# A change to a kernel

A Trainium2 kernel in Tile. Each change is traced through the code before it is run; then its result is given, and at the end why.

## The inputs

From the reference program:

~~~python
D_MODEL = 1024
BATCH = 1
SEQ = 256
DEPTH = 4
N_MEM = 256
HEAD_DIM = 64
N_MIX_HEADS = 12
MIX_WIDTH = N_MIX_HEADS * HEAD_DIM
N_MEM_HEADS = 4
MEM_WIDTH = N_MEM_HEADS * HEAD_DIM
D_FF = 2816
CHUNK = 128
BLOCK_Q = 128
ROPE_THETA = 10000.0
DILATED_GROUPS = ((128, 1), (512, 4), (2048, 16))
HEADS_PER_DIL_GROUP = N_MIX_HEADS // len(DILATED_GROUPS)
DIL_OUT_WIDTH = HEADS_PER_DIL_GROUP * HEAD_DIM
RMS_EPS = 1e-6
LN_EPS = 1e-5
NEG_INF = -1e30
ATTN_SCALE = HEAD_DIM ** -0.5
MAX_POS_OFFSET = 1024
N_NORMS = 6
N_A = (DEPTH + 2) // 3
N_B = (DEPTH + 1) // 3
N_C = DEPTH // 3
A_IN = 2 * MIX_WIDTH + MEM_WIDTH
A_OUT = MIX_WIDTH + MEM_WIDTH
B_IN = 3 * MIX_WIDTH + MEM_WIDTH
B_OUT = DIL_OUT_WIDTH + MEM_WIDTH
C_IN = 3 * MIX_WIDTH + N_MIX_HEADS + MEM_WIDTH
C_OUT = MIX_WIDTH + MEM_WIDTH
kernel_name = 'hybrid_interleaved_gmlp_dilated_fox_macaron'
_drawn_inputs = setup_inputs
def setup_inputs(seed: int = 0) -> dict:
    key = jax.random.key(seed)
    ks = jax.random.split(key, 20)
    f32 = jnp.float32
    def dense(k, shape, fan_in):
        return jax.random.normal(k, shape, f32) * fan_in ** -0.5
    def gain(k, shape):
        return 1.0 + 0.02 * jax.random.normal(k, shape, f32)
    x = jax.random.normal(ks[0], (BATCH, SEQ, D_MODEL), f32)
    mem = jax.random.normal(ks[1], (BATCH, N_MEM, D_MODEL), f32)
    offset = jax.random.randint(ks[2], (BATCH, 1), 0, MAX_POS_OFFSET, dtype=jnp.int32)
    positions = (offset + jnp.arange(SEQ, dtype=jnp.int32)[None, :]).astype(jnp.int32)
    return {
        'x': x,
        'mem': mem,
        'positions': positions,
        'norm_g': gain(ks[3], (DEPTH, N_NORMS, D_MODEL)),
        'mem_norm_g': gain(ks[4], (DEPTH, D_MODEL)),
        'w_mem_kv': dense(ks[5], (DEPTH, D_MODEL, 2 * MEM_WIDTH), D_MODEL),
        'ffn_w_gate_up': dense(ks[6], (DEPTH, 2, D_MODEL, 2 * D_FF), D_MODEL),
        'ffn_w_down': dense(ks[7], (DEPTH, 2, D_FF, D_MODEL), D_FF),
        'a_w_in': dense(ks[8], (N_A, D_MODEL, A_IN), D_MODEL),
        'a_spatial_w': dense(ks[9], (N_A, N_MIX_HEADS, CHUNK, CHUNK), CHUNK),
        'a_spatial_b': gain(ks[10], (N_A, N_MIX_HEADS, CHUNK)),
        'a_v_norm_g': gain(ks[11], (N_A, MIX_WIDTH)),
        'a_w_out': dense(ks[12], (N_A, A_OUT, D_MODEL), A_OUT),
        'b_w_in': dense(ks[13], (N_B, D_MODEL, B_IN), D_MODEL),
        'b_w_out': dense(ks[14], (N_B, B_OUT, D_MODEL), B_OUT),
        'c_w_in': dense(ks[15], (N_C, D_MODEL, C_IN), D_MODEL),
        'c_forget_bias': jax.random.uniform(ks[16], (N_C, N_MIX_HEADS), f32, 1.0, 5.0),
        'c_w_out': dense(ks[17], (N_C, C_OUT, D_MODEL), C_OUT),
    }
def setup_inputs(seed=0):
    import zlib
    import numpy as np
    out = dict(_drawn_inputs(seed))
    spreads = {}
    factors = {'mem_norm_g': 7.029, 'a_spatial_b': 3.575, 'a_v_norm_g': 5.807}
    for name, (base, spread) in spreads.items():
        noise = np.random.default_rng([zlib.crc32(name.encode()), seed]).standard_normal(out[name].shape)
        drawn = base * np.exp(spread * noise) if base else spread * noise
        out[name] = __import__('jax').numpy.asarray(drawn.astype(out[name].dtype))
    for name, factor in factors.items():
        out[name] = (out[name] * factor).astype(out[name].dtype)
    return out
~~~

## The kernel

This version passes the check below. Parts that the changes do not touch are left out, as marked.

~~~python
from collections import deque
from contextlib import ExitStack
import numpy as np
import concourse.bass as bass
import concourse.tile as tile
from concourse import mybir
from concourse._compat import with_exitstack
F32 = mybir.dt.float32
F32R = mybir.dt.float32r
I32 = mybir.dt.int32
BF16 = mybir.dt.bfloat16
AF = mybir.ActivationFunctionType
ALU = mybir.AluOpType
AX = mybir.AxisListType
P = 128
SEQ = 256
D = 1024
KD = D // P
DFF = 2816
NF = DFF // P
DEPTH = 4
NH = 12
HD = 64
MIX = NH * HD
MEMW = 256
EPS = 1e-6
LN_EPS = 1e-5
BIG = 1e30
RING = 10
RAW = 3
HELD = 8
GRP = 4
def pairs(*cols):
    return tuple((c, c + P) for c in cols)
MIX_GROUPS = {
# ... lines 36 to 40 left out
MIX_COLS = {
# ... lines 42 to 45 left out
N_OUT = {0: 8, 1: 4, 2: 8}
SETS = 6
SEVEN = (2, 4)
FILL = {1: (2, 2), 3: (1, 1)}
QUADS = 8
# ... lines 51 to 53 left out
    def fill(n):
        nonlocal nd, order
        order += [("D", l, f, nd + i) for i in range(n)]
        nd += n
# ... lines 58 to 67 left out
def quads(l, f, s):
    return [("Q", l, f, s, q, h) for q in (0, 2, 1, 3) for h in range(2)]
def group_units(width):
    per = min(1024 // width, 8) if width != 384 else 2
    k = 0
    while k < KD:
        n = min(per, KD - k)
        yield k, n
        k += n
def group_width(rng):
    return sum(b - a for a, b in rng)
def mem_units(l):
    return [("K", l, 0), ("K", l, 1), ("V", l, 0), ("V", l, 1)]
# ... lines 81 to 97 left out
def load_order():
    order = []
    for key in plan():
        if key[0] != "S":
            order.append(key)
        elif key[4:] == (0, 0):
            order += quads(*key[1:4])
    return order
def unit_shape(key):
    if key[0] in ("g", "u", "e", "S", "Q"):
        return 2, 512
    if key[0] == "V":
        return 4, 256
    if key[0] == "R":
        return key[4], group_width(MIX_GROUPS[key[1] % 3][key[2]])
    if key[0] in ("C", "K"):
        return 8, 128
    return 1, 1024
# ... lines 116 to 118 left out
    def rows(w, k, n):
        return w[k * P:(k + n) * P].reshape(n, P, -1).transpose(1, 0, 2)
# ... lines 121 to 168 left out
class Trunk:
    def __init__(self, ctx, tc, io):
        self.ctx, self.tc, self.nc, self.io = ctx, tc, tc.nc, io
        pool = lambda name, bufs=1, **kw: ctx.enter_context(tc.tile_pool(name=name, bufs=bufs, **kw))
        self.const = pool("const")
        self.wp = pool("wp")
        self.main = pool("main")
        self.small = pool("small", 4)
        self.ps = pool("ps", space=bass.MemoryType.PSUM)
# ... lines 178 to 189 left out
        self.bg = deque()
# ... lines 191 to 193 left out
    def rot(self, *shape):
        t = self.ps.tile([P, 512], F32, tag="rot", name="rot", bufs=4)
        return t
    def acc(self):
        return self.ps.tile([P, 1024], F32, tag="acc", name="acc", bufs=2)
    def fetch(self, out, key):
        a, b = unit_shape(key)
        o = self.offs[key]
        self.nc.sync.dma_start(out=out, in_=self.io["w"][o:o + P * a * b].rearrange("(p n) -> p n", p=P))
    def load_next(self):
        if self.loaded == len(self.raw_order):
            return
        key = self.raw_order[self.loaded]
        a, b = unit_shape(key)
        t = self.wp.tile([P, 1024], F32, tag="raw", name="raw", bufs=RAW)
        self.fetch(t[:, :a * b], key)
        self.raws.append((t, a * b))
        self.loaded += 1
    def new_quad(self, fp, l, f, s):
        self.quad = [None] * 4
        self.quad_pool = fp
        self.quad_set = (l, f, s)
        self.quad_loads = deque(quads(l, f, s))
    def load_quad(self):
        key = self.quad_loads.popleft()
        q, h = key[4:]
        if h == 0:
            pool, tag = ((self.main, "rows"), (self.main, "mgh"), (self.main, "mgl"), (self.quad_pool, "q22"))[q]
            self.quad[q] = pool.tile([P, 2, 1024], F32, tag=tag, name="quad")
        self.fetch(self.quad[q][:, h, :], key)
    def quads_for(self, key):
        if self.quad is None or self.quad_set != key[1:4]:
            return None
        return max(0, len(self.quad_loads) - (QUADS - (2 * min(key[4], 3) + key[5] + 1)))
    def can_split(self):
        key = self.plan[self.split_n]
        return key[0] != "S" or self.quads_for(key) == 0
    def operand(self, op, h):
        b11, b12, b21, b22 = (t if t is None else t[:, h, :] for t in self.quad)
        add = lambda x, y: self.nc.vector.tensor_tensor(out=x, in0=x, in1=y, op=ALU.add)
        if op == 2:
            add(b11, b12)
        elif op == 3:
            add(b11, b22)
        elif op == 4:
            add(b12, b22)
        elif op == 5:
            add(b21, b11)
        return (b11, b21, b11, b11, b12, b21, b22)[op]
    def split_next(self):
        key = self.plan[self.split_n]
        hi = self.wp.tile([P, 1024], F32R, tag="hi", name="hi", bufs=RING)
        lo = self.wp.tile([P, 1024], F32R, tag="lo", name="lo", bufs=RING)
# ... lines 247 to 256 left out
    def pump(self, lag=1, most=2):
        while most and self.split_n < len(self.plan) and self.split_n < self.released + RING - lag and self.can_split():
            self.split_next()
            most -= 1
    def split(self, hi, lo, src):
        self.nc.scalar.activation(out=hi, in_=src, func=AF.Copy)
        self.nc.vector.tensor_tensor(out=lo, in0=src, in1=hi.bitcast(F32), op=ALU.subtract)
    def take(self, *key):
        assert self.plan[self.taken] == key, (self.plan[self.taken], key)
        while not self.ready:
            self.split_next()
        a, b = unit_shape(key)
        self.taken += 1
        return tuple(t[:, :a * b].rearrange("p (a b) -> p a b", a=a) for t in self.ready.popleft())
    def slot(self, free=0):
        self.released += free
        if self.quad_loads:
            self.load_quad()
        if self.bg:
            self.bg.popleft()()
        self.pump()
    def flush(self, n=0):
        while len(self.bg) > n:
            self.bg.popleft()()
    def mm3(self, out, a, b, start, stop):
        mm = self.nc.tensor.matmul
        mm(out, a[0], b[0], start=start, stop=False)
        mm(out, a[0], b[1], start=False, stop=False)
        mm(out, a[1], b[0], start=False, stop=stop)
    def rows_chunk(self, out, x, k, t, w, kk, start, stop):
        lh = tuple(v[:, k, t * P:(t + 1) * P] for v in x)
        self.mm3(out, lh, tuple(v[:, kk, :] for v in w), start, stop)
    def cols_unit(self, out, x, w):
        for k in range(KD):
            self.mm3(out, tuple(v[:, k, :] for v in w), tuple(v[:, k, :] for v in x), k == 0, k == KD - 1)
    def rsqrt(self, out, ss, eps_tile):
        g = self.nc.gpsimd
        g.tensor_tensor(out=out, in0=ss, in1=eps_tile, op=ALU.add)
        g.tensor_tensor(out=out, in0=out, in1=self.neghalf, op=ALU.pow)
    def gain(self, l, n, tag):
        t = self.main.tile([P, D], F32, tag=tag, name=tag)
        self.nc.sync.dma_start(out=t, in_=self.io["norm_g"][l, n].partition_broadcast(P))
        return t
    def ln_stages(self, st, t, ps, post_scale, post_eps, gpost, gpre):
# ... lines 301 to 303 left out
        junk = lambda: self.main.tile([P, D], BF16, tag="junk", name="junk")
        ss = self.small.tile([P, 1], F32, tag="ss", name="ss", bufs=8)
        r = self.small.tile([P, 1], F32, tag="r", name="r", bufs=8)
        ss2 = self.small.tile([P, 1], F32, tag="ss2", name="ss2", bufs=8)
        r2 = self.small.tile([P, 1], F32, tag="r2", name="r2")
        x = self.x[t]
        def rows():
            if st["rows"] is None:
                st["rows"] = self.main.tile([P, 2, D], F32, tag="rows", name="rows")
            return st["rows"][:, t, :]
        def s1():
            nc.scalar.activation(out=junk(), in_=ps, func=AF.Square, scale=post_scale, accum_out=ss)
            nc.vector.tensor_tensor(out=rows(), in0=ps, in1=gpost, op=ALU.mult)
            self.rsqrt(r, ss, post_eps)
        def s2():
            nc.vector.scalar_tensor_tensor(out=x, in0=rows(), scalar=r, in1=x, op0=ALU.mult, op1=ALU.add)
        def s3():
            nc.scalar.activation(out=junk(), in_=x, func=AF.Square, scale=1 / 32, accum_out=ss2)
            self.rsqrt(r2, ss2, self.eps1)
        def s4():
            nc.vector.scalar_tensor_tensor(out=rows(), in0=x, scalar=r2, in1=gpre, op0=ALU.mult, op1=ALU.mult)
        out = []
        if ps is not None:
# ... lines 327 to 330 left out
    def transpose_rows(self, rows, xt, t, n=KD, keep=None):
        nc = self.nc
        for k0 in range(0, n, 4):
            ps = self.rot()
            for k in range(k0, k0 + 4):
                nc.tensor.transpose(ps[:, (k - k0) * P:(k - k0 + 1) * P], rows[:, k * P:(k + 1) * P], self.ident)
            src = ps.rearrange("p (k t) -> p k t", k=4)
            self.split(xt[0][:, k0:k0 + 4, t * P:(t + 1) * P], xt[1][:, k0:k0 + 4, t * P:(t + 1) * P], src)
            if keep is not None:
                nc.scalar.activation(out=keep(t, k0 // 4), in_=ps, func=AF.Copy)
    def new_xt(self, a="xth", b="xtl"):
        return tuple(self.main.tile([P, KD, SEQ], F32R, tag=n, name=n) for n in (a, b))
    def boundary(self, ys, post, pre):
        st = {}
        gpost = None if post is None else post[0]
        scale, eps = (None, None) if post is None else post[1:]
        def turn(t):
            for stage in self.ln_stages(st, t, None if ys is None else ys[t], scale, eps, gpost, pre):
                stage()
        def trans(t, keep=None):
            if t == 0:
                self.xt = self.new_xt()
            self.transpose_rows(st["rows"][:, t, :], self.xt, t, keep=keep)
        self.trans = trans
        return turn
    def keep(self, t, half):
        self.xf[t, half] = self.main.tile([P, 512], F32, tag="snap", name="xf", bufs=4)
        return self.xf[t, half]
    def setup(self):
        nc, io, c = self.nc, self.io, self.const
        self.x = [c.tile([P, D], F32, name=f"x{t}") for t in range(2)]
        self.ident = c.tile([P, P], F32, name="ident")
        nc.sync.dma_start(out=self.x[0], in_=io["x"][:P, :])
        self.gpre = self.gain(0, 0, "gpre")
# ... lines 365 to 369 left out
        thin = c.tile([P, 96], F32, name="thin")
        self.neghalf, self.eps1, self.eps16 = (thin[:, i:i + 1] for i in range(3))
        self.r_mem = thin[:, 4:6]
        self.mg = thin[:, 8:8 + DEPTH * KD]
        nc.gpsimd.memset(self.neghalf, -0.5)
        nc.gpsimd.memset(self.eps1, EPS)
        nc.gpsimd.memset(self.eps16, 16 * EPS)
        turn = self.boundary(None, None, self.gpre)
        turn(0)
        self.trans(0, keep=self.keep)
        turn(1)
        self.pump(most=RING)
    def setup2(self, fp):
        nc, io, c = self.nc, self.io, self.const
        self.tri1 = c.tile([P, SEQ], F32, name="tri1")
        self.R = c.tile([P, SEQ], F32, name="R")
        def loads():
            nc.sync.dma_start(out=self.tri1, in_=io["tri1"])
            nc.sync.dma_start(out=self.mg, in_=io["mem_g"])
        def squares(t):
            m = self.main.tile([P, D], F32, tag="gpost", name="memrow")
            nc.sync.dma_start(out=m, in_=io["mem"][t * P:(t + 1) * P, :])
            ss = self.small.tile([P, 1], F32, tag="ss", name="ss", bufs=8)
            nc.scalar.activation(out=self.main.tile([P, D], BF16, tag="junk", name="junk"), in_=m, func=AF.Square,
                                 scale=1 / 32, accum_out=ss)
            self.rsqrt(self.r_mem[:, t:t + 1], ss, self.eps1)
        def inverse():
            ps = self.rot()
            for t in range(2):
                d = self.main.tile([P, SEQ], F32, tag="memraw", name="memf", bufs=2)
                nc.vector.tensor_scalar(out=d[:, :P], in0=self.ident, scalar1=self.r_mem[:, t:t + 1], scalar2=None,
                                        op0=ALU.mult)
                nc.tensor.matmul(ps[:, t * P:(t + 1) * P], self.tri1[:, P:2 * P], d[:, :P], start=True, stop=True)
            nc.vector.tensor_copy(out=self.R, in_=ps[:, :SEQ])
        return [loads, lambda: squares(0), lambda: squares(1), inverse]
    def rope_tables(self, fp):
        nc, io, c = self.nc, self.io, self.const
        self.cos = c.tile([P, 2, HD], F32, name="cos")
        self.sin = c.tile([P, 2, HD], F32, name="sin")
        H = HD // 2
        pi = self.small.tile([P, 2], I32, tag="mn", name="pi")
        rt = fp.tile([P, 256], F32, name="rt")
        pf = rt[:, 224:226]
        inv = rt[:, 192:192 + H]
        a, b, kt = (rt[:, 2 * H * i:2 * H * i + 2 * H].rearrange("p (t h) -> p t h", t=2) for i in range(3))
        parts = []
        rest = 2 * np.pi
        for bits in (8, 11, 11):
            e = np.floor(np.log2(rest)) + 1 - bits
            p = float(np.floor(rest * 2.0 ** -e) * 2.0 ** e)
            parts.append(p)
            rest -= p
        parts.append(float(np.float32(rest)))
        magic = 12582912.0
        lim = 3.1415925
        def angles():
            nc.sync.dma_start(out=pi, in_=io["pos"])
            nc.sync.dma_start(out=inv, in_=io["inv_freq"][0].partition_broadcast(P))
            nc.vector.tensor_copy(out=pf, in_=pi)
            for t in range(2):
                nc.vector.tensor_scalar(out=a[:, t], in0=inv, scalar1=pf[:, t:t + 1], scalar2=None, op0=ALU.mult)
        def reduce(dst, src, unit, shift):
            nc.vector.tensor_scalar(out=kt, in0=src, scalar1=float(np.float32(1 / (2 * np.pi * unit))),
                                    scalar2=shift, op0=ALU.mult, op1=ALU.add)
            nc.vector.tensor_scalar(out=kt, in0=kt, scalar1=magic, scalar2=None, op0=ALU.add)
            nc.vector.tensor_scalar(out=kt, in0=kt, scalar1=magic, scalar2=None, op0=ALU.subtract)
            for p in parts:
                nc.vector.scalar_tensor_tensor(out=dst, in0=kt, scalar=-p * unit, in1=src, op0=ALU.mult, op1=ALU.add)
                src = dst
        def table(tab, shift):
            if shift:
                nc.vector.tensor_scalar(out=b, in0=b, scalar1=float(np.float32(np.pi / 2)), scalar2=None, op0=ALU.add)
            nc.vector.tensor_scalar(out=b, in0=b, scalar1=lim, scalar2=-lim, op0=ALU.min, op1=ALU.max)
            nc.scalar.activation(out=tab[:, :, H:], in_=b, func=AF.Sin)
            nc.vector.tensor_scalar(out=tab[:, :, :H], in0=tab[:, :, H:], scalar1=1.0 if shift else -1.0, scalar2=None,
                                    op0=ALU.mult)
        return [angles, lambda: reduce(a, a, 4096.0, 0.0), lambda: reduce(b, a, 1.0, 0.25),
                lambda: table(self.cos, 0.25), lambda: reduce(b, a, 1.0, 0.0), lambda: table(self.sin, 0.0)]
    def ffn(self, l, f, post_next, pre_next, last=False):
        nc, tc = self.nc, self.tc
        with tc.tile_pool(name=f"ffn{l}{f}", bufs=1, reuse_waits="tile") as fp:
# ... lines 451 to 453 left out
            def silu(T, g):
                nc.scalar.activation(out=T, in_=g, func=AF.Tanh, scale=0.5)
                nc.vector.scalar_tensor_tensor(out=T, in0=T, scalar=1.0, in1=g, op0=ALU.add, op1=ALU.mult)
            def tile_T():
                return fp.tile([P, 512], F32, tag="T", name="T", bufs=4)
            def pair(w, ps, i, t):
                for kk in range(2):
                    k = 2 * i + kk
                    self.rows_chunk(ps, xt, k, t, w, kk, k == 0, k == 7)
            def turn_set(s, t):
                if t == 0:
                    if s == SETS - 1:
                        hs[s] = tuple(fp.tile([P, 2, SEQ], F32R, tag=n, name=n) for n in ("eh", "el"))
                    else:
                        hs[s] = tuple(fp.tile([P, 4, SEQ], F32R, tag=n, name=n, bufs=2) for n in ("hh", "hl"))
                n = 2 if s == SETS - 1 else 4
                ps = self.rot()
                for k in range(n):
                    nc.tensor.transpose(ps[:, k * P:(k + 1) * P], T[s][t][:, k * P:(k + 1) * P], self.ident)
                self.split(*(h[:, :n, t * P:(t + 1) * P] for h in hs[s]),
                           ps[:, :n * P].rearrange("p (k t) -> p k t", k=n))
            T = {}
            def first_set():
                T[0] = [tile_T(), tile_T()]
                held = [self.take("g", l, f, 0, i) for i in range(4)]
                for t in range(2):
                    g = self.rot()
                    for i in range(4):
                        pair(held[i], g, i, t)
                        self.slot(t)
                    silu(T[0][t], g)
                    u = self.rot()
                    if t == 0:
                        held.extend(self.take("u", l, f, 0, i) for i in range(4))
                    for i in range(4):
                        pair(held[4 + i], u, i, t)
                        self.slot(t)
                        if t == 0 and i == 2:
                            self.trans(1, keep=self.keep)
                    nc.vector.tensor_tensor(out=T[0][t], in0=T[0][t], in1=u, op=ALU.mult)
            def half(c, s, after=None):
                ps = [self.rot() for _ in range(2)]
                for i in range(4):
                    w = self.take(c, l, f, s, i)
                    for t in range(2):
                        pair(w, ps[t], i, t)
                    self.slot(1)
                    if i == 1 and after:
                        after()
                return ps
            def sums():
                x11, x12, x21, x22 = (self.xf[t, h] for t in range(2) for h in range(2))
                tt = nc.vector.tensor_tensor
                out = []
                for dst, a, b, op in ((x22, x21, x22, ALU.subtract), (x21, x11, x21, ALU.subtract),
                                      (x11, x22, x11, ALU.subtract), (x12, x12, x11, ALU.add)):
                    tt(out=dst, in0=a, in1=b, op=op)
                    y = tuple(fp.tile([P, 4, P], F32R, tag=n, name=n, bufs=4) for n in ("sh", "sl"))
                    self.split(*(v.rearrange("p a b -> p (a b)") for v in y), dst)
                    out.append(y)
                S1, S3, S2, S4 = out
                a11 = tuple(v[:, 0:4, 0:P] for v in xt)
                a12 = tuple(v[:, 4:8, 0:P] for v in xt)
                a22 = tuple(v[:, 4:8, P:] for v in xt)
                return a11, a12, S1, S2, S3, a22, S4
            def product(s, op, ps, fresh=False, after=None):
                for h in range(2):
                    w = self.take("S", l, f, s, op, h)
                    for kk in range(2):
                        a = tuple(v[:, 2 * h + kk, :] for v in left[op])
                        for i, j in ((0, 0), (0, 1), (1, 0)):
                            nc.tensor.matmul(ps, a[i], w[j][:, kk, :], start=fresh and h == kk == i == j == 0,
                                             stop=h == kk == i == 1, skip_group_check=True)
                    if h and after:
                        after()
                    self.slot(1)
            def snap(ps):
                t = self.main.tile([P, 512], F32, tag="snap", name="snap", bufs=4)
                nc.scalar.activation(out=t, in_=ps, func=AF.Copy)
                return t
            def seven(s):
                tt = nc.vector.tensor_tensor
                v = {}
                a, b, c = self.rot(), self.rot(), self.rot()
                T0, T1 = T[s]
                keep = lambda n: lambda: v.__setitem__(n, snap(a))
                product(s, 0, a, True, keep("P1"))
                def c11():
                    tt(out=v["P1"], in0=v["P1"], in1=b, op=ALU.add)
                    silu(T0, v["P1"])
                product(s, 1, b, True, c11)
                turned(s - 1)
                product(s, 2, c, True)
                product(s, 3, a, False, keep("U2"))
                fill(2)
                def c22():
                    v["U3"] = snap(a)
                    tt(out=v["U3"], in0=c, in1=v["U3"], op=ALU.subtract)
                product(s, 4, a, False, c22)
                fill(2)
                def c21():
                    silu(T1, a)
                    tt(out=T1, in0=T1, in1=v["U3"], op=ALU.mult)
                product(s, 5, a, False, c21)
                def c12():
                    tt(out=v["U2"], in0=c, in1=v["U2"], op=ALU.subtract)
                    tt(out=T0, in0=T0, in1=v["U2"], op=ALU.mult)
                product(s, 6, c, False, c12)
            first_set()
            left = sums()
            if (l, f) == (0, 0):
                self.bg.extend(self.setup2(fp) + self.rope_tables(fp))
            gn = {"pre": None}
            def gains():
                gn["post"] = self.gain(l, post_next[0], "gpost")
                if pre_next:
                    gn["pre"] = self.gain(*pre_next, "gpre")
            self.bg.append(gains)
            ys = [self.acc() for _ in range(2)]
            def hT(j, t):
                return tuple(h[:, j % 4, t * P:(t + 1) * P] for h in hs[j // 4])
            def down(j, t, w):
                a = hT(j, t)
                mm = nc.tensor.matmul
                for x, y in ((a[0], w[0]), (a[0], w[1]), (a[1], w[0])):
                    for n in range(2):
                        mm(ys[t][:, n * 512:(n + 1) * 512], x, y[:, 0, n * 512:(n + 1) * 512],
                           start=(j == 0 and x is a[0] and y is w[0]),
                           stop=(j == NF - 1 and x is a[1]))
            def fill(n):
                nonlocal nd
                for _ in range(n):
                    w = self.take("D", l, f, nd)
                    for t in range(2):
                        down(nd, t, w)
                    nd += 1
                    self.slot(1)
            def turned(s):
                turn_set(s, 0)
                turn_set(s, 1)
            for s in range(1, SETS):
                T[s] = [tile_T(), tile_T()]
                if s + 1 in SEVEN:
                    self.new_quad(fp, l, f, s + 1)
                if s in SEVEN:
                    seven(s)
                    if s == max(SEVEN) and f == 0:
                        self.bg.extend(self.mem_gained(l))
                    continue
                after = lambda s=s: turned(s - 1)
                if s == SETS - 1:
                    ps = half("e", s, after)
                    for t in range(2):
                        silu(T[s][t][:, :SEQ], ps[t][:, :SEQ])
                        nc.vector.tensor_tensor(out=T[s][t][:, :SEQ], in0=T[s][t][:, :SEQ], in1=ps[t][:, SEQ:], op=ALU.mult)
                    continue
                ps = half("g", s, after)
                for t in range(2):
                    silu(T[s][t], ps[t])
                fill(FILL[s][0])
                ps = half("u", s)
                for t in range(2):
                    nc.vector.tensor_tensor(out=T[s][t], in0=T[s][t], in1=ps[t], op=ALU.mult)
                fill(FILL[s][1])
            held = [self.take("D", l, f, j) for j in range(nd, NF)]
# ... lines 619 to 634 left out
    def mem_chunk(self, k):
        m = self.main.tile([P, SEQ], F32, tag="memraw", name="memraw", bufs=2)
        self.nc.sync.dma_start(out=m, in_=self.io["mem_t"][k * P:(k + 1) * P, :])
        return m
    def mem_gained(self, l):
        nc = self.nc
        self.memg = self.new_xt("mgh", "mgl")
        def prep(k):
            m = self.mem_chunk(k)
            g = self.mg[:, l * KD + k:l * KD + k + 1]
            hi, lo = (v[:, k, :] for v in self.memg)
            nc.scalar.activation(out=hi, in_=m, func=AF.Copy, scale=g)
            nc.vector.scalar_tensor_tensor(out=lo, in0=m, scalar=g, in1=hi.bitcast(F32), op0=ALU.mult, op1=ALU.subtract)
        return [lambda k=k: prep(k) for k in range(KD)]
    def mem_kv(self, l):
        nc = self.nc
        km = self.mp.tile([P, 2, SEQ], F32, name="km")
        vm = self.mp.tile([P, 2, SEQ], F32, name="vm")
        ps = self.rot().rearrange("p (a b) -> p a b", a=2)
        for c in range(2):
            self.cols_unit(ps[:, c, :], self.memg, self.take("K", l, c))
            self.slot(1)
        nc.vector.tensor_tensor(out=km, in0=ps, in1=self.R.unsqueeze(1).to_broadcast([P, 2, SEQ]), op=ALU.mult)
        self.trans(1)
        ps = self.rot().rearrange("p (a b) -> p a b", a=2)
# ... lines 660 to 665 left out
        for t in range(2):
            nc.scalar.activation(out=vm[:, t, :], in_=ps[:, t, :], func=AF.Copy, scale=self.r_mem[:, t:t + 1])
        return km, vm
    def take_rows(self, l, g):
        n = group_width(MIX_GROUPS[l % 3][g])
        return n, [(k, m, self.take("R", l, g, k, m)) for k, m in group_units(n)]
    def rows_pass(self, held, t, xt):
        n, units = held
        ps = self.rot()
        for k, m, w in units:
            for kk in range(m):
                self.rows_chunk(ps[:, :n], xt, k + kk, t, w, kk, k + kk == 0, k + kk == KD - 1)
            self.slot(t)
        return ps
    def in_rows(self, l, g, xt):
        n = group_width(MIX_GROUPS[l % 3][g])
        ps = [self.rot() for _ in range(2)]
        for k, m in group_units(n):
            w = self.take("R", l, g, k, m)
            for t in range(2):
                for kk in range(m):
                    self.rows_chunk(ps[t][:, :n], xt, k + kk, t, w, kk, k + kk == 0, k + kk == KD - 1)
            self.slot(1)
        return ps
    def cols_halves(self, l, c, xt, done):
        s = {}
        def half(i):
            if i == 0:
                s["ps"] = self.rot().rearrange("p (a b) -> p a b", a=2)
            self.cols_unit(s["ps"][:, i, :], xt, self.take("C", l, c + i))
            self.slot(1)
            if i == 1:
                done(s["ps"])
        return [lambda: half(0), lambda: half(1)]
    def in_cols(self, l, c, xt):
        got = []
        for f in self.cols_halves(l, c, xt, got.append):
            f()
        return got[0]
    def q_mem(self, l, c0, xt):
        qm = self.mp.tile([P, 2, SEQ], F32, name="qm")
        ps = self.in_cols(l, c0, xt)
        self.nc.scalar.activation(out=qm, in_=ps, func=AF.Copy, scale=-0.125)
        return qm
    def weigh(self, p, mn, den):
        nc = self.nc
        nc.scalar.activation(out=p, in_=p, func=AF.Exp, scale=-1.0, bias=mn, accum_out=den)
        rd = self.small.tile([P, 1], F32, tag="rd", name="rd")
        nc.vector.reciprocal(out=rd, in_=den)
        nc.vector.tensor_scalar(out=p, in0=p, scalar1=rd, scalar2=None, op0=ALU.mult)
    def turn_probs(self, blocks, dsts):
        nc = self.nc
        for b0 in range(0, len(blocks), 4):
            n = min(4, len(blocks) - b0)
            ps = self.rot()
            for i in range(n):
                nc.tensor.transpose(ps[:, i * P:(i + 1) * P], blocks[b0 + i], self.ident)
            src = ps[:, :n * P].rearrange("p (a b) -> p a b", b=P)
            if b0:
                nc.scalar.activation(out=dsts[:, b0:b0 + n, :], in_=src, func=AF.Copy)
            else:
                nc.vector.tensor_copy(out=dsts[:, b0:b0 + n, :], in_=src)
    def pair_steps(self, mp, blk, q, k, v, i, vcol, yt, soft, o, tiles, last):
        nc = self.nc
        def step(t):
# ... lines 731 to 733 left out
            def S():
                sp = self.acc().rearrange("p (e k) -> p e k", e=2)
                for e in range(2):
                    nc.tensor.matmul(sp[:, e, :w], q[e * HD:(e + 1) * HD, i, t * P:(t + 1) * P],
                                     k[e * HD:(e + 1) * HD, i, :w], start=True, stop=True)
                p = s["p"] = mp.tile([P, 2, SEQ], F32, tag="p", name="p", bufs=self.pbufs)
                soft(p, sp, i, t, w)
            def T():
                pt = s["pt"] = mp.tile([P, 4, P], F32, tag="pt", name="pt", bufs=2)
                self.turn_probs([s["p"][:, e, b * P:(b + 1) * P] for e in range(2) for b in range(nk)], pt)
            def V():
                dst = o(i, t)
                for b in range(nk):
                    for e in range(2):
                        c = vcol + (2 * i + e) * HD
                        nc.tensor.matmul(dst[e * HD:(e + 1) * HD], v[:, b, c:c + HD], s["pt"][:, e * nk + b, :],
                                         start=(b == 0), stop=(b == nk - 1))
                last(i, t)
            return S, T, V
        return [step(t) for t in range(2)]
    def mem_steps(self, mp, qm, km, vm, yt, blk):
        nc = self.nc
        ops = {}
        def soft(p, sp, i, t, w):
            mn = self.small.tile([P, 2], F32, tag="mn", name="mn")
            nc.vector.tensor_reduce(out=mn, in_=sp[:, :, :SEQ], axis=AX.X, op=ALU.min)
            den = self.small.tile([P, 2], F32, tag="md", name="md")
            rd = self.small.tile([P, 2], F32, tag="mrd", name="mrd")
            for e in range(2):
                nc.scalar.activation(out=p[:, e, :], in_=sp[:, e, :SEQ], func=AF.Exp, scale=-1.0, bias=mn[:, e:e + 1],
                                     accum_out=den[:, e:e + 1])
            nc.vector.reciprocal(out=rd, in_=den)
            for e in range(2):
                nc.vector.tensor_scalar(out=p[:, e, :], in0=p[:, e, :], scalar1=rd[:, e:e + 1], scalar2=None, op0=ALU.mult)
        def o(i, t):
            if i == 0:
                ops[t] = self.rot()[:, :2 * P].rearrange("p (a b) -> p a b", a=2)
            return ops[t][:, i, :]
        def last(i, t):
            if i == 1:
                self.split(yt[0][:, blk:blk + 2, t * P:(t + 1) * P], yt[1][:, blk:blk + 2, t * P:(t + 1) * P], ops[t])
        a, b = (self.pair_steps(mp, blk, qm, km, vm, i, 0, yt, soft, o, lambda t: 2, last) for i in range(2))
        return [a[0], b[0]], [a[1], b[1]]
    def weave(self, seq):
        for x in seq:
            if isinstance(x, tuple):
                step, part = x
                step["sto".index(part)]()
                if part == "o":
                    self.pump()
            else:
                x()
    def out_first(self, l, n, yt, post, pre):
        o = {"w": [], "y": [], "n": n, "yt": yt}
        def chain():
            o["turn"] = self.boundary(o["y"], (post, 1 / 32, self.eps1), pre)
            o["turn"](0)
        return o, [lambda j=j: self.out_step(l, o, 0, j) for j in range(n)], chain
    def out_step(self, l, o, t, j):
        if j == 0:
            o["y"].append(self.acc())
        if t == 0:
            o["w"].append(self.take("O", l, j))
        w = o["w"][j]
        a = tuple(v[:, j, t * P:(t + 1) * P] for v in o["yt"])
        for x, y in ((a[0], w[0]), (a[0], w[1]), (a[1], w[0])):
            for h in range(2):
                self.nc.tensor.matmul(o["y"][t][:, h * 512:(h + 1) * 512], x, y[:, 0, h * 512:(h + 1) * 512],
                                      start=(j == 0 and x is a[0] and y is w[0]),
                                      stop=(j == o["n"] - 1 and x is a[1]))
        self.slot(t)
    def out_rest(self, l, o):
        self.trans(0, keep=self.keep)
        for j in range(o["n"]):
            self.out_step(l, o, 1, j)
        o["turn"](1)
    def mixer(self, l, j):
        kind = "abc"[l % 3]
        self.pbufs = (3, 4, 3)[l % 3]
        with self.tc.tile_pool(name=f"mix{l}", bufs=1, reuse_waits="tile") as mp:
            self.mp = mp
            getattr(self, "mix_" + kind)(mp, l, j, self.xt)
    def gains(self, l):
        return self.gain(l, 3, "gpost"), self.gain(l, 4, "gpre")
    def mix_a(self, mp, l, j, xt):
        nc, io = self.nc, self.io
        sw = mp.tile([P, NH, P], F32, name="sw")
        nc.sync.dma_start(out=sw, in_=io["sw"][j])
        bt = mp.tile([P, 6, P], F32, name="bt")
        for e in range(2):
            nc.sync.dma_start(out=bt[e * HD:(e + 1) * HD], in_=io["sb"][j, e].partition_broadcast(HD))
        vg = mp.tile([P, MIX], F32, name="vg")
        nc.sync.dma_start(out=vg, in_=io["vg"][j].partition_broadcast(P))
        vr = mp.tile([P, 2, MIX], F32, name="vr")
        ut = mp.tile([P, 6, SEQ], F32, name="ut")
        def gelu(ps, n, dst):
            z = mp.tile([P, 512], F32, tag="z2", name="z2", bufs=2)[:, :n]
            nc.scalar.activation(out=z, in_=ps, func=AF.Square)
            nc.gpsimd.tensor_scalar(out=z, in0=z, scalar1=0.044715, scalar2=1.0, op0=ALU.mult, op1=ALU.add)
            nc.vector.tensor_tensor(out=z, in0=z, in1=ps, op=ALU.mult)
            nc.scalar.activation(out=z, in_=z, func=AF.Tanh, scale=float(np.sqrt(2 / np.pi)))
            nc.vector.scalar_tensor_tensor(out=dst, in0=z, scalar=1.0, in1=ps, op0=ALU.add, op1=ALU.mult)
        def norm(t):
            bs = self.small.tile([P, 3, 6], F32, tag="bs", name="bs", bufs=2)
            for i in range(3):
                nc.vector.bn_stats(out=bs[:, i, :], in_=vr[:, t, i * 256:(i + 1) * 256])
            mv = self.small.tile([P, 2], F32, tag="mv", name="mv", bufs=2)
            nc.vector.bn_aggr(out=mv, in_=bs)
            r = self.small.tile([P, 1], F32, tag="vr", name="vr_", bufs=4)
            nc.vector.tensor_scalar(out=r, in0=mv[:, 1:2], scalar1=4.0, scalar2=16 * LN_EPS, op0=ALU.mult, op1=ALU.add)
            nc.gpsimd.tensor_tensor(out=r, in0=r, in1=self.neghalf, op=ALU.pow)
            nc.vector.scalar_tensor_tensor(out=vr[:, t, :], in0=vr[:, t, :], scalar=mv[:, 0:1], in1=vg,
                                           op0=ALU.subtract, op1=ALU.mult)
            nc.gpsimd.tensor_scalar(out=vr[:, t, :], in0=vr[:, t, :], scalar1=r, scalar2=None, op0=ALU.mult)
        held = [self.take_rows(l, 0)]
        first = [self.rows_pass(held[0], 0, xt)]
        held.append(self.take_rows(l, 1))
        first.append(self.rows_pass(held[1], 0, xt))
        km, vm = self.mem_kv(l)
        gpost, gpre = self.gains(l)
        gelu(first[0], 512, vr[:, 0, 0:512])
        gelu(first[1][:, :256], 256, vr[:, 0, 512:768])
        a = self.rows_pass(held[0], 1, xt)
        b = self.rows_pass(held[1], 1, xt)
        gelu(a, 512, vr[:, 1, 0:512])
        gelu(b[:, :256], 256, vr[:, 1, 512:768])
        qm = self.q_mem(l, 0, xt)
        nc.gpsimd.tensor_tensor(out=sw, in0=sw, in1=self.tri1[:, :P].unsqueeze(1).to_broadcast([P, NH, P]), op=ALU.mult)
        nc.vector.tensor_scalar(out=bt, in0=bt, scalar1=0.5, scalar2=None, op0=ALU.mult)
        for t in range(2):
            norm(t)
        yt = self.new_xt("mgh", "mgl")
        def gate(i, ps):
            gelu(ps.rearrange("p a b -> p (a b)"), 512, ut[:, 2 * i:2 * i + 2, :].rearrange("p a b -> p (a b)"))
        def mixing(i):
            m = self.rot().rearrange("p (h c d) -> p h c d", h=2, c=2)
            for pr in range(2):
                for c in range(2):
                    for e in range(2):
                        h = 4 * i + 2 * pr + e
                        nc.tensor.matmul(m[e * HD:(e + 1) * HD, pr, c, :], vr[:, c, h * HD:(h + 1) * HD], sw[:, h, :],
                                         start=True, stop=True)
            g = mp.tile([P, 2, 2, P], F32, tag="z2", name="g", bufs=2)
            nc.vector.tensor_tensor(out=g, in0=m, in1=bt[:, 2 * i:2 * i + 2, :].unsqueeze(2).to_broadcast([P, 2, 2, P]),
                                    op=ALU.add)
            gf = g.rearrange("p h c d -> p (h c d)")
            nc.vector.tensor_tensor(out=gf, in0=gf, in1=ut[:, 2 * i:2 * i + 2, :].rearrange("p a b -> p (a b)"), op=ALU.mult)
            self.split(*(v[:, 2 * i:2 * i + 2, :].rearrange("p a b -> p (a b)") for v in yt), gf)
        m0, m1 = self.mem_steps(mp, qm, km, vm, yt, 6)
# ... lines 883 to 891 left out
    def mix_b(self, mp, l, j, xt):
        nc = self.nc
        mask = mp.tile([P, 3, SEQ], F32, name="mb")
        nc.sync.dma_start(out=mask, in_=self.io["mask_b"])
        qk = mp.tile([P, 12, SEQ], F32, name="qk")
        vr = mp.tile([P, 2, 2, 384], F32, name="vr")
        H = HD // 2
        def rope(ps, t):
            a = mp.tile([P, 512], F32, tag="p", name="ra", bufs=4)
            b = mp.tile([P, 512], F32, tag="p", name="rb", bufs=4)
            p3, a3, b3 = (v.rearrange("p (h d) -> p h d", d=HD) for v in (ps, a, b))
            nc.vector.tensor_tensor(out=a3, in0=p3, in1=self.cos[:, t, :].unsqueeze(1).to_broadcast([P, 8, HD]), op=ALU.mult)
            for lo, hi in ((0, H), (H, HD)):
                nc.vector.tensor_tensor(out=b3[:, :, lo:hi], in0=p3[:, :, H - lo:HD - lo],
                                        in1=self.sin[:, t, lo:hi].unsqueeze(1).to_broadcast([P, 8, H]), op=ALU.mult)
            nc.vector.tensor_tensor(out=a, in0=a, in1=b, op=ALU.add)
            return a
        def turn(c0, nq, a, t):
            ps = self.rot().rearrange("p (k c) -> p k c", k=4)
            for k in range(4):
                nc.tensor.transpose(ps[:, k, :], a[:, k * P:(k + 1) * P], self.ident)
            for c, d, f in ((0, nq, -0.125), (nq, 4, 1.0)):
                if d > c:
                    nc.scalar.activation(out=qk[:, c0 + c:c0 + d, t * P:(t + 1) * P], in_=ps[:, c:d, :], func=AF.Copy,
                                         scale=f)
        def turn1(a, t):
            ps = self.rot().rearrange("p (k c) -> p k c", k=4)
            for k in range(4):
                nc.tensor.transpose(ps[:, k, :], a[:, k * P:(k + 1) * P], self.ident)
            for c, d, f in ((0, 2, 1.0), (2, 4, -0.125)):
                nc.scalar.activation(out=qk[:, 4 + c:4 + d, t * P:(t + 1) * P], in_=ps[:, c:d, :], func=AF.Copy, scale=f)
        h0 = self.take_rows(l, 0)
        r0 = rope(self.rows_pass(h0, 0, xt), 0)
        h1 = self.take_rows(l, 1)
        r1 = rope(self.rows_pass(h1, 0, xt), 0)
        km, vm = self.mem_kv(l)
        gpost, gpre = self.gains(l)
        turn(0, 3, r0, 0)
        turn1(r1, 0)
        r0 = rope(self.rows_pass(h0, 1, xt), 1)
        r1 = rope(self.rows_pass(h1, 1, xt), 1)
        ps = self.in_rows(l, 2, xt)
# ... lines 934 to 939 left out
        def step(sp, t):
# ... lines 941 to 944 left out
            def qi(g):
                return (0, 1, 2, 6, 7, 8)[3 * sp + g]
            def ki(g):
                return (3, 4, 5, 9, 10, 11)[3 * sp + g]
            def S():
                s["p"] = []
                for e in range(2):
# ... lines 952 to 955 left out
                    p = mp.tile([P, 3, SEQ], F32, tag="p", name="bp", bufs=4)[:, :, :w]
                    mn = self.small.tile([P, 1], F32, tag="bmn", name="bmn")
                    den = self.small.tile([P, 1], F32, tag="bden", name="bden")
# ... lines 959 to 962 left out
            def T():
                s["pt"] = []
                for e in range(2):
                    pt = mp.tile([P, 6, P], F32, tag="pt", name="bpt", bufs=2)
                    self.turn_probs([s["p"][e][:, g, b * P:(b + 1) * P] for g in range(3) for b in range(nk)], pt)
                    s["pt"].append(pt)
            def V():
                o = self.rot()[:, :P]
                for b in range(3 * nk):
                    for e in range(2):
                        c = (2 * (b // nk) + e) * HD
                        nc.tensor.matmul(o[e * HD:(e + 1) * HD], vr[:, sp, b % nk, c:c + HD], s["pt"][e][:, b, :],
                                         start=(b == 0), stop=(b == 3 * nk - 1))
                self.split(*(v[:, sp, t * P:(t + 1) * P] for v in yt), o)
# ... lines 977 to 981 left out
            def unit(i):
                if i == 0:
                    ps.extend(self.rot() for _ in range(2))
                k, m = units[i]
                w = self.take("R", l, g, k, m)
                for t in range(2):
                    for kk in range(m):
                        self.rows_chunk(ps[t][:, :n], xt, k + kk, t, w, kk, k + kk == 0, k + kk == KD - 1)
                self.slot(1)
                if i == len(units) - 1:
                    done(ps)
            return [lambda i=i: unit(i) for i in range(len(units))]
        r = []
        def v_rest(ps):
            for t in range(2):
                nc.scalar.activation(out=vr[:, 1, t, :], in_=ps[t][:, :384], func=AF.Copy)
        def turn_last():
            for t in range(2):
                turn(8, 1, r[t], t)
# ... lines 1001 to 1013 left out
    def mix_c(self, mp, l, j, xt):
        nc = self.nc
        mask = mp.tile([P, SEQ], F32, name="mc")
        nc.sync.dma_start(out=mask, in_=self.io["mask_c"])
        fb = mp.tile([P, NH], F32, name="fb")
        nc.sync.dma_start(out=fb, in_=self.io["fbias"][j].partition_broadcast(P))
        qT = mp.tile([P, 6, SEQ], F32, name="qT")
        kT = mp.tile([P, 6, SEQ], F32, name="kT")
        vr = mp.tile([P, 2, MIX], F32, name="vr")
        lf = mp.tile([P, 2, NH], F32, name="lf")
        ta = mp.tile([P, 2, NH], F32, name="ta")
        ct = mp.tile([NH, SEQ], F32, name="ct")
        cr = mp.tile([P, 2, NH], F32, name="cr")
        cb = mp.tile([P, NH, SEQ], F32, name="cb")
        def evac(ps, t):
            nc.scalar.activation(out=vr[:, t, 0:512], in_=ps[0], func=AF.Copy)
            nc.vector.tensor_tensor(out=lf[:, t, :], in0=ps[1][:, 256:268], in1=fb, op=ALU.add)
            nc.scalar.activation(out=vr[:, t, 512:768], in_=ps[1][:, 0:256], func=AF.Copy)
# ... lines 1032 to 1036 left out
        gpost, gpre = self.gains(l)
# ... lines 1038 to 1043 left out
        def sums():
            tri, ones = self.tri1[:, :P], self.tri1[:, P:]
            a = self.rot()
            nc.tensor.matmul(a[:NH, :SEQ], lf[:, 0, :], self.tri1, start=True, stop=False)
            nc.tensor.matmul(a[:NH, P:SEQ], lf[:, 1, :], tri, start=False, stop=True)
            nc.scalar.activation(out=ct, in_=a[:NH, :SEQ], func=AF.Copy)
            b = self.rot()
            nc.tensor.matmul(b[:, 0:NH], tri, lf[:, 0, :], start=True, stop=True)
            nc.tensor.matmul(b[:, NH:2 * NH], ones, lf[:, 0, :], start=True, stop=False)
            nc.tensor.matmul(b[:, NH:2 * NH], tri, lf[:, 1, :], start=False, stop=True)
            nc.vector.tensor_copy(out=cr, in_=b[:, :2 * NH].rearrange("p (t h) -> p t h", t=2))
            d = self.dram.tile([NH, SEQ], F32, name="cd")
            nc.gpsimd.dma_start(out=d, in_=ct)
            nc.gpsimd.dma_start(out=cb, in_=d.rearrange("h s -> (h s)").partition_broadcast(P).rearrange("p (h s) -> p h s", h=NH))
        def qk(i, ps):
            nc.scalar.activation(out=qT[:, i, :], in_=ps[:, 0, :], func=AF.Copy, scale=-0.125)
            nc.scalar.activation(out=kT[:, i, :], in_=ps[:, 1, :], func=AF.Copy)
# ... lines 1061 to 1063 left out
        def soft(p, sp, i, t, w):
            for e in range(2):
                h = 2 * i + e
                pe = p[:, e, :w]
                mn = self.small.tile([P, 1], F32, tag="bmn", name="cmn")
                den = self.small.tile([P, 1], F32, tag="bden", name="cden")
                nc.vector.scalar_tensor_tensor(out=pe, in0=sp[:, e, :w], scalar=cr[:, t, h:h + 1], in1=cb[:, h, :w],
                                               op0=ALU.subtract, op1=ALU.add)
                nc.vector.tensor_tensor_reduce(out=pe, in0=pe, in1=mask[:, SEQ - w:], scale=1.0, scalar=3e38,
                                               op0=ALU.add, op1=ALU.min, accum_out=mn)
                self.weigh(pe, mn, den)
        def out(i, t):
            if t == 0:
                ops[i] = self.rot()[:, :SEQ]
            return ops[i][:, t * P:(t + 1) * P]
        def last(i, t):
            if i >= 3:
                self.split(*(v[:, i, t * P:(t + 1) * P] for v in yt), ops[i][:, t * P:(t + 1) * P])
            elif t == 1:
                self.split(yt[0][:, i, :], yt[1][:, i, :], ops[i])
# ... lines 1084 to 1100 left out
    def run(self):
        nj = {0: 0, 1: 0, 2: 0}
        self.setup()
        for l in range(DEPTH):
            self.ffn(l, 0, (1,), (l, 2))
            self.mixer(l, nj[l % 3])
            nj[l % 3] += 1
            last = l == DEPTH - 1
            self.ffn(l, 1, (5,), None if last else (l + 1, 0), last)
@with_exitstack
def trunk_kernel(ctx: ExitStack, tc: tile.TileContext, io):
    Trunk(ctx, tc, io).run()
def kernel(**inputs):
# ... lines 1114 to 1132 left out
    for name, a in host.items():
        a = np.ascontiguousarray(a)
        arrays[f"in_{name}"] = a
        io[name] = nc.dram_tensor(f"in_{name}", a.shape, mybir.dt.from_np(a.dtype), kind="ExternalInput").ap()
    io["out"] = nc.dram_tensor("out_x", (SEQ, D), F32, kind="ExternalOutput").ap()
# ... lines 1138 to 1142 left out
~~~

## The check

Each version is built for the chip and then run in the instruction-level simulator with its race detector on. The run must end, and the outputs must be finite and agree with the reference within bounds. A version can fail by a data race, a semaphore race, a deadlock, NaN or inf, wrong values, a read of memory that it has not written, or a refusal by the build. The simulator fills memory that was never written with NaN and refuses most reads of bytes that still belong to an earlier tile. Tile gives a tile its slot at its first write; tiles of one tag take their slots in the order in which the code first writes them, while other ready work may be reordered; a deadlock over slots is found when the kernel is built.

## Change 1, to the kernel above

~~~diff
--- before.py
+++ after.py
@@ -379,7 +379,7 @@
         self.trans(0, keep=self.keep)
         turn(1)
         self.pump(most=RING)
-    def setup2(self, fp):
+    def setup2(self):
         nc, io, c = self.nc, self.io, self.const
         self.tri1 = c.tile([P, SEQ], F32, name="tri1")
         self.R = c.tile([P, SEQ], F32, name="R")
@@ -491,14 +491,14 @@
                         if t == 0 and i == 2:
                             self.trans(1, keep=self.keep)
                     nc.vector.tensor_tensor(out=T[0][t], in0=T[0][t], in1=u, op=ALU.mult)
-            def half(c, s, after=None):
+            def half(c, s, after=None, at=1):
                 ps = [self.rot() for _ in range(2)]
                 for i in range(4):
                     w = self.take(c, l, f, s, i)
                     for t in range(2):
                         pair(w, ps[t], i, t)
                     self.slot(1)
-                    if i == 1 and after:
+                    if i == at and after:
                         after()
                 return ps
             def sums():
@@ -561,14 +561,13 @@
                 product(s, 6, c, False, c12)
             first_set()
             left = sums()
-            if (l, f) == (0, 0):
-                self.bg.extend(self.setup2(fp) + self.rope_tables(fp))
             gn = {"pre": None}
             def gains():
                 gn["post"] = self.gain(l, post_next[0], "gpost")
                 if pre_next:
                     gn["pre"] = self.gain(*pre_next, "gpre")
-            self.bg.append(gains)
+            if (l, f) != (0, 0):
+                self.bg.append(gains)
             ys = [self.acc() for _ in range(2)]
             def hT(j, t):
                 return tuple(h[:, j % 4, t * P:(t + 1) * P] for h in hs[j // 4])
@@ -597,12 +596,16 @@
                     self.new_quad(fp, l, f, s + 1)
                 if s in SEVEN:
                     seven(s)
+                    if s == min(SEVEN) and (l, f) == (0, 0):
+                        self.bg.extend(self.setup2() + [gains])
+                    if s == min(SEVEN) and (l, f) == (0, 1):
+                        self.bg.extend(self.rope_tables(fp))
                     if s == max(SEVEN) and f == 0:
                         self.bg.extend(self.mem_gained(l))
                     continue
                 after = lambda s=s: turned(s - 1)
                 if s == SETS - 1:
-                    ps = half("e", s, after)
+                    ps = half("e", s, after, 2)
                     for t in range(2):
                         silu(T[s][t][:, :SEQ], ps[t][:, :SEQ])
                         nc.vector.tensor_tensor(out=T[s][t][:, :SEQ], in0=T[s][t][:, :SEQ], in1=ps[t][:, SEQ:], op=ALU.mult)
@@ -828,9 +831,8 @@
         ut = mp.tile([P, 6, SEQ], F32, name="ut")
         def gelu(ps, n, dst):
             z = mp.tile([P, 512], F32, tag="z2", name="z2", bufs=2)[:, :n]
-            nc.scalar.activation(out=z, in_=ps, func=AF.Square)
-            nc.gpsimd.tensor_scalar(out=z, in0=z, scalar1=0.044715, scalar2=1.0, op0=ALU.mult, op1=ALU.add)
-            nc.vector.tensor_tensor(out=z, in0=z, in1=ps, op=ALU.mult)
+            nc.scalar.activation(out=z, in_=ps, func=AF.Square, scale=float(np.sqrt(0.044715)))
+            nc.vector.scalar_tensor_tensor(out=z, in0=z, scalar=1.0, in1=ps, op0=ALU.add, op1=ALU.mult)
             nc.scalar.activation(out=z, in_=z, func=AF.Tanh, scale=float(np.sqrt(2 / np.pi)))
             nc.vector.scalar_tensor_tensor(out=dst, in0=z, scalar=1.0, in1=ps, op0=ALU.add, op1=ALU.mult)
         def norm(t):
@@ -844,7 +846,7 @@
             nc.gpsimd.tensor_tensor(out=r, in0=r, in1=self.neghalf, op=ALU.pow)
             nc.vector.scalar_tensor_tensor(out=vr[:, t, :], in0=vr[:, t, :], scalar=mv[:, 0:1], in1=vg,
                                            op0=ALU.subtract, op1=ALU.mult)
-            nc.gpsimd.tensor_scalar(out=vr[:, t, :], in0=vr[:, t, :], scalar1=r, scalar2=None, op0=ALU.mult)
+            nc.scalar.activation(out=vr[:, t, :], in_=vr[:, t, :], func=AF.Copy, scale=r)
         held = [self.take_rows(l, 0)]
         first = [self.rows_pass(held[0], 0, xt)]
         held.append(self.take_rows(l, 1))
~~~

### Trace

**1. The diff, hunk by hunk.**
- `setup2(self)` loses its `fp` argument. It touches const `tri1` and `R`, the `thin` slices `mg` and `r_mem`, tags `gpost`, `junk`, `ss`, `memraw`, and one `rot` bank.
- `half` gains `at=1`, the unit after which `after()` runs.
- The early `bg.extend(setup2 + rope_tables)` goes. `gains` is queued at the start of an ffn except in (0,0).
- After `seven(2)`, (0,0) queues `setup2() + [gains]` and (0,1) queues `rope_tables(fp)`. The tiles are `rt` in fp, `pi` in small tag `mn`, and const `cos`/`sin`.
- `half("e", s, after, 2)` runs `turned(4)` one unit later (tags `hh`/`hl`, `rot`).
- `gelu`: scaled Square on ScalarE, one VectorE op, and the GpSimd op is gone (`z2`).
- `norm`: the last scaling of `vr` moves from GpSimd to ScalarE.

**2. The new names.** The printed body of `setup2` never uses `fp`, and the only printed call is `self.setup2()`. `self.tri1` and `self.R` are now bound after `seven(2)` of ffn(0,0). Their printed readers are `inverse`, `mem_kv`, `mix_a` and `mix_c`. `mixer(0)` runs after `ffn(0,0)` returns, so the names exist by then.

**3. Do the five (0,0) entries run before their results are needed?** `slot` pops one entry per call. In s=3, `half("g")` makes 4 slots, `fill(FILL[3][0])` makes 1, `half("u")` makes 4 and the last fill makes 1, which is 10. The pops are i=0 `loads`, i=1 `squares(0)`, i=2 `squares(1)`, i=3 `inverse`, and the fill's slot takes `gains`. The queue is empty with five slots left. `mem_gained(0)` is appended only after `seven(4)`, and its `prep` reads `self.mg[...]`, which the DMA in `loads` wrote. `gn["post"]` and `gn["pre"]` are filled in s=3, while the boundary at the ffn's end lies in left-out lines 619-634, after the loop. Every producer precedes its reader.

**4. Could `inverse` run out of PSUM slots at its new place?** `rot` has 4 slots. In half(g,3) the order of first writes is ps0, ps1, then two `turned(2)` tiles after i=1, then the tile of `inverse` after i=3. The `turned` tiles are released by `split`, whose ops need the transposes and the `hh`/`hl` slots of hs[0], whose last readers are the fills of s=1, coded earlier. If `inverse` had to take ps0's slot instead, it would wait for the `silu` reads. Those need ps0's matmuls and a `T` slot, which T[1] leaves after `turned(1)` inside `seven(2)`, and all of these are coded before `slot(1)` at i=3. Ahead of half(g,3), `seven(2)` holds a, b and c. The last reader of c is `c12`, of a `c21`, of b `c11`, all coded earlier. The old version popped the same four entries at the same i in half(g,1), also with two `turned` tiles. No cycle appears.

**5. Tag `gpost` and the sync queue.** Three tiles follow one another: memrow 0, memrow 1, gain. The DMA of memrow 1 waits for `activation(... in_=m, func=AF.Square ...)` on memrow 0, and the gain waits for the second Square. Each Square needs only its own DMA, the `junk` slot and an `ss` slot of 8. ScalarE work ahead of a Square consists of splits whose raw loads precede it in the code, so the wait points backwards. The gain for `gpre` needs the old `gpre` released, and that tile's readers are the LN stages of ffn(0,0)'s start. Quad loads for set 4 use `rows`, `mgh`, `mgl` and `q22`, none of which `setup2` touches.

**6. `rope_tables` in ffn(0,1).** Here `gains` is queued at the start and popped in s=1. After `seven(2)` six entries come in, and the ten slots of s=3 take them all: angles, two reduces with tables between, ending at `table(self.sin, 0.0)`. No `mem_gained` follows because f=1. The first reader of `cos`/`sin` is `rope` in `mix_b`, layer 1, after ffn(1,0). `rt` belongs to the pool of this same ffn, so no entry outlives the pool. `pi` sits in tag `mn`, used by `mem_steps` in mixer 0. Its four older tiles end with the Exp that takes `bias=mn`, so `pi` finds a free slot. Inside `rt`, a, b and kt cover columns 0-191, `inv` 192-223 and `pf` 224-225, with no overlap.

**7. Space.** `rt` is 256 fp32, 1 KiB per partition, and moves from the pool of ffn(0,0) to that of ffn(0,1). The two run the same printed tags. Const already holds `cos`, `sin`, `tri1` and `R`, whose shapes are unchanged. The total cannot be formed from the printed lines.

**8. `at=2` in the "e" half.** Does anything between i=1 and i=2 need `hs[4]`? Slot 1 runs a `prep`, which touches `memraw`, `mgh` and `mgl`, and `pump`, so nothing does. `hh` has two slots: hs[4] takes the slot of hs[2], which serves j=8..11. By then the fills have done 4 (s=1) + 4 (seven 2) + 2 (s=3) + 4 (seven 4) = 14 columns, so j=0..13 are past and hs[2] is free. T[5] takes slots that T[3] left, whose transposes were made in `turned(3)` inside `seven(4)`. `after` still runs once, since i reaches 2, and the `take` order is unchanged.

**9. `gelu`.** The old value was (0.044715·x² + 1)·x. Square with scale √0.044715 gives 0.044715·x², by the form func(scale·in + bias) that the Trainium skill's ScalarE page states. The new VectorE op then forms (z + 1)·x, the same number up to rounding. Its inputs are `z` in SBUF and `ps` in PSUM, and the PSUM page allows a VectorE instruction at most one tensor input from PSUM; this has one. Its scalar is an immediate, and widths agree: 512 for the wide calls, `[:, :256]` with n=256 for the narrow one. The Square and VectorE reads of `ps` are ordered through `z`.

**10. `norm`.** `activation(... AF.Copy, scale=r)` takes a [P,1] fp32 pointer scale, which the ScalarE page allows. `mem_kv` scales a Copy the same way with `r_mem`. `r` is written by the GpSimd pow and read across engines, and `vr[:, t, :]` is written by VectorE just before; both are tracked tile accesses that Tile orders. The output is in place over identical addresses. The readers in `mixing` are matmuls with `vr` as fp32, still after the write.

**11. Weighing.** The riskiest new access is the `self.mg` read in `prep` after the late load. It closes because s=3's first slot pops `loads`, ahead of `self.bg.extend(self.mem_gained(l))`. Next is `inverse` in half(g,3), closed by step 4. What remains are left-out lines (the end of ffn and parts of `mix_b`) and the unformed space total. The forecast is that the version passes.

Verdict before the run: it passes the check (chance of passing: 90 in 100).

### Result

The version passed the check. It also gave the right result on a Trainium2 chip.

## Why change 1 passed

A near version deadlocked:

~~~text
DeadlockException: Deadlock detected!
Tile memrow_939 (needed by I-940, InstDMACopy from kernel.py::391) is waiting for a slot of tag 'gpost' of pool 'main' (bufs=1); all of that tag's slots are held by gpost_400.
Tile gpre_1941 (needed by I-1942, InstDMACopy from kernel.py::298) is waiting for a slot of tag 'gpre' (without tag= or offset=, a tile's tag is its name) of pool 'main' (bufs=1); all of that tag's slots are held by gpre_402.
Tile raw_1130 (needed by I-1131, InstDMACopy from kernel.py::202) is waiting for a slot of tag 'raw' (without tag= or offset=, a tile's tag is its name) of pool 'wp' (bufs=3); all of that tag's slots are held by raw_882, raw_896, raw_924.
[cut]
~~~

From that version to this one:

~~~diff
--- before.py
+++ after.py
@@ -567,5 +567,6 @@
                 if pre_next:
                     gn["pre"] = self.gain(*pre_next, "gpre")
-            self.bg.append(gains)
+            if (l, f) != (0, 0):
+                self.bg.append(gains)
             ys = [self.acc() for _ in range(2)]
             def hT(j, t):
@@ -597,5 +598,5 @@
                     seven(s)
                     if s == min(SEVEN) and (l, f) == (0, 0):
-                        self.bg.extend(self.setup2())
+                        self.bg.extend(self.setup2() + [gains])
                     if s == min(SEVEN) and (l, f) == (0, 1):
                         self.bg.extend(self.rope_tables(fp))
~~~

The easiest break was the order of the tiles on tag `gpost` of pool `main`, which has one slot. `squares` writes its two `memrow` tiles there, and `gains` then loads the post gain there. The gain's readers come with the boundary at the end of ffn(0,0), whose lines are left out; they need the whole down projection.

`self.bg.extend(self.setup2() + [gains])` puts both memrows ahead of the gain, and `if (l, f) != (0, 0)` drops the earlier entry. Each memrow is released by its own Square.

The near version still ran `self.bg.append(gains)` at the start of ffn(0,0). The first slot of s=1 popped it, so `gpost_400` and `gpre_402` were taken before `setup2` was queued after `seven(2)`. The message shows the result: `memrow_939` waits for 'gpost', held by `gpost_400`.

The memrow DMA is on the sync queue, as are the weight loads. The readers that would free `gpost_400` likely need those weights; the message is cut and does not print what links the weight loads to the memrow. The waiting raw and gpre tiles are likely consequences.

The passing kernel before the change queued setup2 ahead of `gains`, which protected the same lines. The rule on slots comes from the message and the code.

The trace in hindsight. Step 5 decided it: "memrow 0, memrow 1, gain" is the order that the near version broke, and each wait there points backwards. Step 11 nevertheless ranked the `self.mg` read first.

Step 5 is false in "the LN stages of ffn(0,0)'s start": the old gpre is read by the stages that `turn(0)` and `turn(1)` run in `setup`.

Step 8 is false in "Slot 1 runs a `prep`": `self.slot(1)` precedes `after()`, so the slot passed over is that of i=2, and it pops a prep only where f is 0.

Step 6 is false in "two reduces with tables between": the list has three reduces, and the first two follow each other with no table between; the count of six entries holds. Step 5 is also too narrow in "consists of splits": the Tanh of `silu` and the Copies of `snap` run on ScalarE ahead of the Squares too, but they are coded earlier, so its conclusion stands.

The pass settles the space total of step 7 and the left-out ffn end and parts of `mix_b` that step 11 left open. The chip run was correct as well.

To carry over. When background work is moved later and shares a one-slot tag with a tile held to the end of the phase, check that the short-lived tiles are still first written before the long-lived one.
